# A change to a kernel

A Trainium2 kernel in raw Bass. Each change is traced through the code before it is run; then its result is given, and at the end why.

## The inputs

From the reference program:

~~~python
D_MODEL = 1024
BATCH = 1
SEQ = 256
DEPTH = 1
N_MIXERS = 2
EPS = 1e-5
CONV_WIDTH = 31
CONF_INNER = D_MODEL
SSM_EXPAND = 2
D_INNER = SSM_EXPAND * D_MODEL
SSM_HEAD_DIM = 64
SSM_HEADS = D_INNER // SSM_HEAD_DIM
SSM_GROUPS = 8
SSM_STATE = 128
SSM_CONV = 4
SSD_CHUNK = 128
SSM_CONV_DIM = D_INNER + 2 * SSM_GROUPS * SSM_STATE
SSM_IN_WIDTH = 2 * D_INNER + 2 * SSM_GROUPS * SSM_STATE + SSM_HEADS
N_EXPERTS = 32
TOP_K = 4
D_FF = D_MODEL
SWIGLU_LIMIT = 7.0
SWIGLU_ALPHA = 1.702
MOE_BLOCK = 256
kernel_name = 'hybrid_conformer_mamba2_moe_adaln'
~~~

The reference program's inputs, by name, type and shape:

~~~text
x: float32 [1, 256, 1024]
c: float32 [1, 1024]
ada_w: float32 [1, 1024, 6144]
ada_b: float32 [1, 6144]
mix_norm_g: float32 [1, 1024]
ffn_norm_g: float32 [1, 1024]
conf_pw1_w: float32 [1, 1024, 2048]
conf_pw1_b: float32 [1, 2048]
conf_dw_w: float32 [1, 31, 1024]
conf_dw_b: float32 [1, 1024]
conf_ln_g: float32 [1, 1024]
conf_ln_b: float32 [1, 1024]
conf_pw2_w: float32 [1, 1024, 1024]
conf_pw2_b: float32 [1, 1024]
ssm_in_w: float32 [0, 1024, 6176]
ssm_conv_w: float32 [0, 4, 4096]
ssm_conv_b: float32 [0, 4096]
ssm_dt_bias: float32 [0, 32]
ssm_a_log: float32 [0, 32]
ssm_d: float32 [0, 32]
ssm_norm_g: float32 [0, 2048]
ssm_out_w: float32 [0, 2048, 1024]
router_w: float32 [1, 1024, 32]
router_b: float32 [1, 32]
exp_w1: float32 [1, 32, 1024, 2048]
exp_b1: float32 [1, 32, 2048]
exp_w2: float32 [1, 32, 1024, 1024]
exp_b2: float32 [1, 32, 1024]
final_norm_g: float32 [1024]
~~~

## The kernel

This version passes the check below. Parts that the changes do not touch are left out, as marked.

~~~python
from contextlib import ExitStack
import concourse.bass as bass
from concourse import mybir
F32 = mybir.dt.float32
BF16 = mybir.dt.bfloat16
I32 = mybir.dt.int32
U32 = mybir.dt.uint32
ALU = mybir.AluOpType
ACT = mybir.ActivationFunctionType
AX = mybir.AxisListType
P = 128
EPS = 1e-5
# ... lines 13 to 26 stand in the diff
    TAPS = dw_w.shape[1]
    PAD = TAPS - 1
# ... lines 29 to 37 stand in the diff
    for t in range(KT):
        stream += [("pw1", t), ("ada", KT + 2 * t), ("ada", KT + 2 * t + 1)]
    stream += [("pw2", q) for q in range(4)]
# ... lines 41 to 47 stand in the diff
            return ctx.enter_context(nc.sbuf_tensor(name, shape, dt))
        def sem(name):
            return ctx.enter_context(nc.semaphore(name))
        ring = sb("ring", [P, RING, 2048])
        xT = sb("xT", [P, KT, T])
        hT = sb("hT", [P, KT, T])
        acc = sb("acc", [P, TT, D])
        arena = sb("arena", [P, KT * (PAD + T) + KT * T])
        upad = arena[:, 0:KT * (PAD + T)].rearrange("p (k s) -> p k s", k=KT)
        conv = arena[:, KT * (PAD + T):].rearrange("p (k s) -> p k s", k=KT)
        hsplit = arena[:, 0:3 * TT * D // 2].bitcast(BF16).rearrange("p (a t d) -> p a t d", a=3, t=TT)
        scratch = sb("scratch", [P, KT, T])
# ... lines 60 to 66 stand in the diff
        onehot = sb("onehot", [P, 2, TT, P])
        onehotT = sb("onehotT", [P, 2, TT, P])
        vrow = onehot[:, 0, 0, :]
# ... lines 70 to 80 stand in the diff
        a1 = sb("a1", [P, KT])
        a2 = sb("a2", [P, KT])
# ... lines 83 to 88 stand in the diff
        mean_of = sb("mean_of", [P, P])
# ... lines 90 to 96 stand in the diff
        gateT = logT
        logit = sb("logit", [P, TT, E])
# ... lines 99 to 106 left out
        hits, gates4 = (flat[:, at:at + TT * TOP_K * E].rearrange("p (t k e) -> p t k e", t=TT, k=TOP_K)
                        for at in (D, D + TT * TOP_K * E))
# ... lines 109 to 140 stand in the diff
        used = sem("chunks_used")
        s_const, s_const_v = sem("const_ready"), sem("const_v_ready")
        p_vec, p_dw, p_x, v_vec, v_dw = sem("vec_turned"), sem("dw_turned"), sem("x_turned"), sem("vcol_ready"), sem("dwcol_ready")
        v_xa, v_xv, s_sq, p_st, s_root, s_rstd = (sem(n) for n in
            ("xT_by_act", "xT_by_dve", "squares_ready", "stat_ready", "root_ready", "rstd_ready"))
        s_cact, s_cwide, s_b1f, s_acc_free = sem("cact_ready"), sem("cwide_ready"), sem("b1_split"), sem("acc_free")
# ... lines 147 to 154 left out
        s_negm, s_prob, s_mask, p_pos, s_tab = sem("negmax_ready"), sem("prob_ready"), sem("mask_ready"), sem("pos_done"), sem("tables_ready")
        s_gate, p_gT, s_gT, p_g2, s_b2g, p_b2, p_x2, s_x2c = (sem(n) for n in
            ("gate_ready", "gate_turned", "gateT_ready", "g2_spread", "b2g_ready", "b2_done", "x2_turned", "x2_copied"))
        dve = sem("vector_steps")
        pool_s = sem("gpsimd_steps")
        sel_ready, xg_done, xg_ready, oT_done, oT_ready = (sem(n) for n in
            ("select_ready", "gathered", "xg_ready", "onehot_turned", "onehotT_ready"))
        g_clamped, sig_ready, act_ready, aT_done, aT_ready = (sem(n) for n in
            ("g_clamped", "sigmoid_ready", "act_ready", "act_turned", "actT_ready"))
# ... lines 164 to 176 stand in the diff
                sp.dma_start(vrow[at:at + k, :], v.rearrange("(r b) -> r b", b=P)).then_inc(s_vec, 16)
            sp.dma_start(acc[:, :, :], x[0].rearrange("(t p) d -> p t d", p=P)).then_inc(s_x, 16)
# ... lines 179 to 192 left out
            for n, (what, k) in enumerate(stream):
# ... lines 194 to 196 left out
                if what == "ada":
                    src = ada_w[0, (k % KT) * P:(k % KT + 1) * P, k // KT * 2048:(k // KT + 1) * 2048]
                elif what == "pw1":
                    dst = dst.rearrange("p (h k n) -> p h k n", h=2, k=KT)
                    src = pw1_v[:, :, :, k * P:(k + 1) * P]
                else:
                    dst = dst.rearrange("p (k n) -> p k n", k=KT)
                    src = pw2_v[:, :, k * 256:(k + 1) * 256]
# ... lines 205 to 232 stand in the diff
            sp.wait_ge(s_out, 16 * TT)
        @block.gpsimd
        def _(pool):
            n = [0]
            def step(ins):
                n[0] += 1
                ins.then_inc(pool_s, 1)
# ... lines 240 to 243 left out
            pool.affine_select(out=ident[:, :], in_=ident[:, :], compare_op=ALU.not_equal, fill=1.0,
                               base=0, pattern=[[-1, P]], channel_multiplier=1).then_inc(s_const, 1)
            for r in range(2):
                pool.affine_select(out=pick[:, r, :], in_=pick[:, r, :], compare_op=ALU.not_equal, fill=1.0,
# ... lines 248 to 254 stand in the diff
            for b in range(4):
                t, d0 = b // 2, (b % 2) * 512
# ... lines 257 to 260 left out
        def _(a):
            n = [0]
            def step(ins):
                n[0] += 1
                ins.then_inc(act_s, 1)
                return n[0]
# ... lines 267 to 351 left out
            for t in range(TT):
                a.activation(prob[:, t, :], top[:, t, 0:TOP_K], ACT.Exp, bias=negm[:, t:t + 1],
                             accum_out=psum4[:, t:t + 1]).then_inc(s_prob, 1)
            for b in range(4):
                t, d0 = b // 2, (b % 2) * 512
                a.wait_ge(p_h2, b + 1)
# ... lines 358 to 400 stand in the diff
                             bias=eps[:, 0:1]).then_inc(s_fr, 1)
        @block.vector
        def _(v):
            n = [0]
            def step(ins):
                n[0] += 1
                ins.then_inc(dve, 1)
                return n[0]
            def link(ins):
                v.wait_ge(dve, step(ins))
            step(v.memset(ones_bf[:, :], 1.0))
            step(v.memset(mean_of[:, :], 1.0 / D))
            step(v.memset(slot[:, :, :], -1.0))
# ... lines 414 to 426 stand in the diff
            v.tensor_copy(dwcol[:, :], bank[1][:, 0:KT * TAPS]).then_inc(v_dw, 1)
            for b in range(2):
                v.wait_ge(p_x, b + 3)
                v.tensor_copy(xT[:, 4 + 2 * b:6 + 2 * b, :],
                              bank[4 + b][:, :].rearrange("p (k s) -> p k s", k=2)).then_inc(v_xv, 1)
# ... lines 432 to 513 left out
            for q in range(4):
                v.tensor_tensor(conv[:, 2 * q:2 * q + 2, :], conv[:, 2 * q:2 * q + 2, :],
                                over_tiles(rstd, 2), ALU.mult).then_inc(s_nrm, 1)
# ... lines 517 to 527 stand in the diff
            v.wait_ge(s_x2, KT)
            rstd_out(3)
            for q in range(4):
                v.tensor_tensor(hT[:, 2 * q:2 * q + 2, :], xT[:, 2 * q:2 * q + 2, :],
                                over_tiles(rstd, 2), ALU.mult).then_inc(s_n2, 1)
                k = 2 * q + 1
                v.wait_ge(s_n2, q + 1)
                v.tensor_scalar(hT[:, k, :], hT[:, k, :], a2[:, k:k + 1], modcol[:, 1, 8 + k:9 + k],
# ... lines 536 to 542 stand in the diff
            v.wait_ge(p_log2, 1)
            link(v.tensor_copy(logit[:, :, :], bank[7][:, 0:TT * E].rearrange("p (t e) -> p t e", t=TT)))
# ... lines 545 to 547 left out
            v.tensor_scalar(negm[:, :], top[:, :, 0], -1.0, None, ALU.mult).then_inc(s_negm, 1)
# ... lines 549 to 567 left out
            v.tensor_reduce(gate[:, :, 1:E + 1], gates4[:, :, :, :].rearrange("p t k e -> p t e k"), AX.X,
                            ALU.add).then_inc(s_gate, 1)
            v.wait_ge(p_pos, 1)
# ... lines 571 to 596 stand in the diff
                v.wait_ge(s_hi, b + 1)
                if b >= 2:
                    v.wait_ge(s_lo, b - 1)
                v.tensor_tensor(rest[b % 2], bank[1 + b][:, :], hsplit[:, 0, t, d0:d0 + 512], ALU.subtract
                                ).then_inc(s_rest, 1)
                take_b2(b)
# ... lines 603 to 689 stand in the diff
                v.reciprocal(frstd[:, t:t + 1], fin[:, t:t + 1]).then_inc(s_ff, 1)
                v.wait_ge(s_ff, t + 1)
                v.scalar_tensor_tensor(out=acc[:, t, :], in0=acc[:, t, :], scalar=frstd[:, t:t + 1], in1=fng,
                                       op0=ALU.mult, op1=ALU.mult).then_inc(s_fin, 1)
# ... lines 694 to 700 stand in the diff
            for k in range(KT):
                ins = tr(bank[1][:, k * TAPS:(k + 1) * TAPS], dwrow[:, k * P:(k + 1) * P], ident[0:TAPS, 0:TAPS])
# ... lines 703 to 834 left out
            pe.wait_ge(s_b2g, 1)
            for b in range(4):
# ... lines 837 to 949 stand in the diff
def kernel(**inputs):
# ... lines 951 to 963 left out
~~~

## The check

Each version is built for the chip and then run in the instruction-level simulator with its race detector on. The run must end, and the outputs must be finite and agree with the reference within bounds. A version can fail by a data race, a semaphore race, a deadlock, NaN or inf, wrong values, a read of memory that it has not written, or a refusal by the build. The simulator fills memory that was never written with NaN and refuses most reads of bytes that still belong to an earlier tile. The race detector takes semaphore waits and drains, with what follows from them, as order. Queue order serves between TensorE's matmuls and transposes, except in the row-tile case below; on another engine it does not order a compute instruction's write after an earlier compute instruction's read, whatever the distance. It also counts as data races, when nothing orders them, two engines on one PSUM bank and 32-partition quadrant, reads included; two matmuls from different row tiles of one tiling mode into one bank and quadrant; and two Pool instructions in which different Q7 cores both read or both write the same 16 partitions, the cores being counted from each operand's start partition. A wait on an engine's compute instruction covers its earlier compute instructions. Most reads of SBUF or PSUM bytes last written under another tensor's name are refused, padding included.

## Change 1, to the kernel above

~~~diff
--- before.py
+++ after.py
@@ -13,14 +13,14 @@
 LIMIT = 7.0
 ALPHA = 1.702
 TOP_K = 4
-SLOTS = 64
-RING = 16
-UNROLL = 4
+NARROW = 64
+WIDE = 128
+RING = 12
+UNROLL = 2
 PE_TAPS = 6
 DIAGS = 2 * PE_TAPS
 def build_trunk(nc, x, c, ada_w, ada_b, mix_g, ffn_g, pw1_w, pw1_b, dw_w, dw_b, ln_g, ln_b,
-                pw2_w, pw2_b, router_w, router_b, exp_w1, exp_b1, exp_w2, exp_b2, final_g, out,
-                capacity=SLOTS):
+                pw2_w, pw2_b, router_w, router_b, exp_w1, exp_b1, exp_w2, exp_b2, final_g, out):
     T, D = x.shape[1], x.shape[2]
     E = router_w.shape[2]
     F = exp_w2.shape[2]
@@ -29,9 +29,7 @@
     KT = D // P
     TT = T // P
     H = F // 2
-    NB = T // SLOTS
-    CAND = E * (NB - 1)
-    EXTRA = 16
+    EXTRA = 8
     NCH = 12
     GROUPS = 3
     stream = [("ada", k) for k in range(KT)]
@@ -41,7 +39,7 @@
     number = {what: n for n, what in enumerate(stream)}
     CH_EXP = len(stream)
     ITEMS = E + EXTRA
-    assert CAND == 96 and E == 32 and T == 256 and D == 1024 and (UNROLL * NCH) % RING == 0
+    assert E == 32 and T == 2 * WIDE and D == 1024 and NCH == RING and CH_EXP % RING == 0
     ctx = ExitStack()
     with ctx:
         def sb(name, shape, dt=F32):
@@ -60,7 +58,7 @@
         flat = scratch[:, :, :].rearrange("p k s -> p (k s)")
         diag = flat[:, 0:DIAGS * P].rearrange("p (n c) -> p n c", n=DIAGS)
         convb = flat[:, DIAGS * P:DIAGS * P + T]
-        g_lim, u_lim, sig, act = (flat[:, n * H:(n + 1) * H] for n in range(4))
+        g_lim, u_lim = ([flat[:, (2 * n + h) * H:(2 * n + h + 1) * H] for h in range(2)] for n in range(2))
         b2g = flat[0:E, 0:D]
         rest = [flat[:, (2 + n) * H:(3 + n) * H] for n in range(2)]
         glu = sb("glu", [P, 2, T])
@@ -70,11 +68,12 @@
         root, rstd = (onehotT[:, n, :, :].rearrange("p t c -> p (t c)") for n in range(2))
         vcol = sb("vcol", [P, 120])
         dwcol = sb("dwcol", [P, KT * TAPS])
-        xg = sb("xg", [P, 2, KT, SLOTS])
-        dwrow = xg[:, :, :, :].rearrange("p a k s -> p (a k s)")[0:TAPS, :]
-        actT = sb("actT", [P, 4, P])
-        modrow = actT[:, :, :].rearrange("p q c -> p (q c)")
-        ysb = sb("ysb", [P, H])
+        xg = sb("xg", [P, 2, KT, WIDE])
+        dwrow = xg[:, :, :, :].rearrange("p a k s -> p (a k s)")[0:TAPS, 0:D]
+        act = sb("act", [P, F])
+        actT = sb("actT", [P, 8, P])
+        modrow = actT[:, 0:4, :].rearrange("p q c -> p (q c)")
+        ysb = sb("ysb", [P, 2, H])
         cact = sb("cact", [P, KT])
         cwide = sb("cwide", [P, KT, 32])
         modcol = sb("modcol", [P, GROUPS, 16])
@@ -83,6 +82,7 @@
         g1b = sb("g1b", [P, KT])
         b1s = sb("b1s", [3 * E, 2 * F], BF16)
         g2half = sb("g2half", [P, H])
+        g2full = sb("g2full", [P, D])
         rw = sb("rw", [P, KT, E])
         rb = sb("rb", [E, 1])
         ident = sb("ident", [P, P])
@@ -90,7 +90,8 @@
         ones_bf = sb("ones_bf", [P, P], BF16)
         before = sb("before", [P, P], BF16)
         pick = sb("pick", [P, 2, P])
-        iota_s = sb("iota_s", [P, 2, SLOTS])
+        iota_n = sb("iota_n", [P, 2, NARROW])
+        iota_w = sb("iota_w", [P, WIDE])
         iota_e = sb("iota_e", [P, E])
         eps = sb("eps", [P, 1])
         logT = sb("logT", [E, T])
@@ -109,32 +110,31 @@
         mask = sb("mask", [P, TT, E])
         mask_bf = sb("mask_bf", [P, TT, E], BF16)
         most = sb("most", [P, 1])
-        flag = sb("flag", [P, 1], I32)
+        over = sb("over", [P, E])
+        wide = sb("wide", [P, E + 2], I32)
+        extras = sb("extras", [P, 1], I32)
         slot = sb("slot", [P, TT, ITEMS + 1])
         gate = sb("gate", [P, TT, ITEMS + 1])
         bsel = sb("bsel", [3 * E, ITEMS + 1], BF16)
-        onehot_bf = sb("onehot_bf", [P, 2, TT, SLOTS], BF16)
-        bias_of = sb("bias_of", [3 * E, 2, SLOTS], BF16)
+        onehot_bf = sb("onehot_bf", [P, 2, TT, WIDE], BF16)
+        bias_of = sb("bias_of", [3 * E, 2, WIDE], BF16)
         ssq = sb("ssq", [P, TT])
         fin = sb("fin", [P, TT])
         frstd = sb("frstd", [P, TT])
-        m3 = glu[:, :, CAND:CAND + CAND // 2].bitcast(BF16)
-        t3 = glu[:, :, 0:CAND].rearrange("p t (b e) -> p t b e", e=E)
-        t3T = cwide[0:CAND, :, :].rearrange("p k c -> p (k c)")
-        thr = sb("thr", [CAND, 1])
-        filled = sb("filled", [CAND, 1])
-        filled_bf = sb("filled_bf", [CAND, 1], BF16)
-        rank = g1b[0:CAND, 0:1]
-        take = sb("take", [CAND, EXTRA])
-        take_bf = a1[0:CAND, :].bitcast(BF16)
-        rep = glu[0:CAND, 0, 160:160 + CAND // 2].bitcast(BF16).rearrange("p (b e) -> p b e", e=E)
-        ecol = glu[0:CAND, 1, 160:160 + E]
-        enum = g1b[0:CAND, 1:2]
-        eidx = modcol[0:1, 0, :].bitcast(I32)
+        filled = sb("filled", [E, 1])
+        filled_bf = sb("filled_bf", [E, 1], BF16)
+        rank = sb("rank", [E, 1])
+        take = sb("take", [E, EXTRA])
+        take_bf = sb("take_bf", [E, EXTRA], BF16)
+        rep3 = sb("rep3", [E, 3, E], BF16)
+        enum = sb("enum", [E, 1])
+        picked = sb("picked", [E, E])
+        eidx = sb("eidx", [1, EXTRA], I32)
+        t2 = sb("t2", [P, TT, E])
+        t2T = sb("t2T", [E, T])
         fng = xT[:, 0:4, :].rearrange("p k s -> p (k s)")
         bank = [ctx.enter_context(nc.psum_tensor(f"bank{n}", [P, 512], F32)) for n in range(8)]
-        G_PS, U_PS, Y_PS, X_PS, A_PS, O_PS = bank[0:6]
-        S_PS = bank[6:8]
+        S_PS = [bank[6:8], bank[4:6]]
         s_x, s_vec, s_dw, s_b1 = sem("x_in"), sem("vec_in"), sem("dw_in"), sem("b1_in")
         s_rw, s_g2b, s_fng, s_out = sem("rw_in"), sem("late_in"), sem("fng_in"), sem("out_done")
         landed = [sem(f"landed{n}") for n in range(RING)]
@@ -164,13 +164,21 @@
         y_ready, sc_done, acc_done, u_clamped, mid_act = (sem(n) for n in
             ("y_ready", "scattered", "accumulated", "u_clamped", "glu_product"))
         x_p, x_v, x_sp = sem("extra_pe"), sem("extra_dve"), sem("extra_experts")
-        s_ssq, s_fr, s_fin, s_ff = sem("sumsq_ready"), sem("final_root"), sem("final_scaled"), sem("final_rstd")
+        s_sum, s_ssq, s_fr, s_fin, s_ff = sem("sum_ready"), sem("sumsq_ready"), sem("final_root"), sem("final_scaled"), sem("final_rstd")
         block = ctx.enter_context(nc.Block())
         C0, MG, FG, PB1, DB, LG, LB, PB2, AB = 0, 8, 16, 24, 40, 48, 56, 64, 72
         def w_slot(n):
             return ring[:, n % RING, :]
         def chunk_in(n):
             return landed[n % RING], 16 * (n // RING + 1)
+        def widths(eng, it):
+            return [eng.value_load(wide[0:1, bass.ds(it * UNROLL + j, 1)], min_val=0, max_val=1)
+                    for j in range(UNROLL + 2)]
+        def either(eng, is_wide, emit):
+            with eng.If(is_wide > 0):
+                emit(True)
+            with eng.Else():
+                emit(False)
         @block.sync
         def _(sp):
             def row(v, at, k):
@@ -205,28 +213,25 @@
                 sp.dma_start(dst, src).then_inc(landed[n % RING], 16)
             w1_rows = exp_w1[0].rearrange("e (k p) n -> e k p n", p=P)
             w2_rows = exp_w2[0].rearrange("e (q a p) n -> e q p a n", p=P, a=2)
-            def expert(it, j, e):
+            def expert(i, e):
                 for q in range(NCH):
-                    n = CH_EXP + j * NCH + q
-                    sp.wait_ge(used, it * (UNROLL * NCH) + (n - RING + 1))
+                    sp.wait_ge(used, i * NCH + (CH_EXP + q - RING + 1))
                     if q < KT:
-                        sp.dma_start(w_slot(n), w1_rows[bass.ds(e, 1), q, :, :].rearrange("e p n -> (e p) n")
-                                     ).then_inc(landed[n % RING], 16)
+                        dst = w_slot(q)
+                        src = w1_rows[bass.ds(e, 1), q, :, :].rearrange("e p n -> (e p) n")
                     else:
-                        sp.dma_start(w_slot(n).rearrange("p (a n) -> p a n", a=2),
-                                     w2_rows[bass.ds(e, 1), q - KT, :, :, :].rearrange("e p a n -> (e p) a n")
-                                     ).then_inc(landed[n % RING], 16)
-            with sp.Fori(0, E // UNROLL) as it:
-                for j in range(UNROLL):
-                    expert(it, j, it * UNROLL + j)
+                        dst = w_slot(q).rearrange("p (a n) -> p a n", a=2)
+                        src = w2_rows[bass.ds(e, 1), q - KT, :, :, :].rearrange("e p a n -> (e p) a n")
+                    sp.dma_start(dst, src).then_inc(landed[q], 16)
+            with sp.Fori(0, E) as e:
+                expert(e, e)
             sp.wait_ge(s_tab, 1)
-            more = sp.value_load(flag[0:1, 0:1], min_val=0, max_val=1)
+            more = sp.value_load(extras[0:1, 0:1], min_val=0, max_val=EXTRA)
             with sp.If(more > 0):
                 sp.wait_ge(x_sp, 1)
-                with sp.Fori(E // UNROLL, ITEMS // UNROLL) as it:
-                    for j in range(UNROLL):
-                        e = sp.value_load(eidx[0:1, bass.ds(it * UNROLL + (j - E), 1)], min_val=0, max_val=E - 1)
-                        expert(it, j, e)
+                with sp.Fori(0, more) as i:
+                    e = sp.value_load(eidx[0:1, bass.ds(i, 1)], min_val=0, max_val=E - 1)
+                    expert(i + E, e)
             for t in range(TT):
                 sp.wait_ge(s_fin, t + 1)
                 sp.dma_start(out[0, t * P:(t + 1) * P, :], acc[:, t, :]).then_inc(s_out, 16)
@@ -248,7 +253,9 @@
                                    base=-(64 + 32 * r), pattern=[[0, P]], channel_multiplier=1).then_inc(s_const, 1)
             pool.affine_select(out=before[:, :], in_=before[:, :], compare_op=ALU.is_gt, fill=0.0,
                                base=0, pattern=[[1, P]], channel_multiplier=-1).then_inc(s_const, 1)
-            pool.iota(iota_s[:, :, :], pattern=[[0, 2], [1, SLOTS]], base=0, channel_multiplier=0,
+            pool.iota(iota_w[:, :], pattern=[[1, WIDE]], base=0, channel_multiplier=0,
+                      allow_small_or_imprecise_dtypes=True).then_inc(s_const, 1)
+            pool.iota(iota_n[:, :, :], pattern=[[0, 2], [1, NARROW]], base=0, channel_multiplier=0,
                       allow_small_or_imprecise_dtypes=True).then_inc(s_const, 1)
             pool.iota(iota_e[:, :], pattern=[[1, E]], base=0, channel_multiplier=0,
                       allow_small_or_imprecise_dtypes=True).then_inc(s_const, 1)
@@ -358,43 +365,56 @@
                 a.activation(hsplit[:, 0, t, d0:d0 + 512], bank[1 + b][:, :], ACT.Copy).then_inc(s_hi, 1)
                 a.wait_ge(s_rest, b + 1)
                 a.activation(hsplit[:, 1, t, d0:d0 + 512], rest[b % 2], ACT.Copy).then_inc(s_mid, 1)
-            def xg_out(cnt, b):
+            def xg_out(cnt, b, w):
                 a.wait_ge(xg_done, cnt)
-                a.activation(xg[:, b, :, :], X_PS[:, :].rearrange("p (k s) -> p k s", k=KT),
-                             ACT.Copy).then_inc(xg_ready, 1)
+                if w:
+                    a.activation(xg[:, b, 0:4, :], bank[4][:, :].rearrange("p (k s) -> p k s", k=4), ACT.Copy)
+                    a.activation(xg[:, b, 4:8, :], bank[5][:, :].rearrange("p (k s) -> p k s", k=4),
+                                 ACT.Copy).then_inc(xg_ready, 1)
+                else:
+                    a.activation(xg[:, b, :, 0:NARROW], bank[4][:, :].rearrange("p (k s) -> p k s", k=KT),
+                                 ACT.Copy).then_inc(xg_ready, 1)
             def oT_out(cnt, b):
                 a.wait_ge(oT_done, cnt)
-                a.activation(onehotT[:, b, :, :], O_PS[:, 0:TT * P].rearrange("p (t s) -> p t s", t=TT),
+                a.activation(onehotT[:, b, :, :], bank[6][:, 0:TT * P].rearrange("p (t s) -> p t s", t=TT),
                              ACT.Copy).then_inc(oT_ready, 1)
-            def item(it, j, extra):
-                i = it * UNROLL
-                a.wait_ge(g_clamped, i + (j + 1))
-                a.activation(sig, g_lim, ACT.Sigmoid, scale=ALPHA).then_inc(sig_ready, 1)
-                xg_out(i + (j + 2 + extra), (j + 1) % 2)
-                oT_out(i + (j + 2 + extra), (j + 1) % 2)
-                a.wait_ge(aT_done, i + (j + 1))
-                a.activation(actT[:, :, :], A_PS[:, :].rearrange("p (q s) -> p q s", q=4),
-                             ACT.Copy).then_inc(aT_ready, 1)
-            xg_out(1, 0)
+            def sigmoids(i2, w):
+                c = H if w else H // 2
+                for h in range(2):
+                    a.wait_ge(g_clamped, i2 + (h + 1))
+                    a.activation(act[:, h * c:(h + 1) * c], g_lim[h][:, 0:c], ACT.Sigmoid,
+                                 scale=ALPHA).then_inc(sig_ready, 1)
+            def actT_out(i2, w):
+                q = 4 if w else 2
+                for h in range(2):
+                    a.wait_ge(aT_done, i2 + (h + 1))
+                    a.activation(actT[:, q * h:q * h + q, :],
+                                 bank[5 - h][:, 0:q * P].rearrange("p (q s) -> p q s", q=q),
+                                 ACT.Copy).then_inc(aT_ready, 1)
+            def item(it, j, ws):
+                i, i2 = it * UNROLL, it * (2 * UNROLL) + 2 * j
+                either(a, ws[j + 1], lambda w: sigmoids(i2, w))
+                either(a, ws[j + 2], lambda w: xg_out(i + (j + 2), 1 - j, w))
+                oT_out(i + (j + 2), 1 - j)
+                either(a, ws[j + 1], lambda w: actT_out(i2, w))
+            a.wait_ge(s_tab, 1)
+            w0 = a.value_load(wide[0:1, 1:2], min_val=0, max_val=1)
             oT_out(1, 0)
+            either(a, w0, lambda w: xg_out(1, 0, w))
             with a.Fori(0, E // UNROLL) as it:
+                ws = widths(a, it)
                 for j in range(UNROLL):
-                    item(it, j, 0)
-            a.wait_ge(s_tab, 1)
-            more = a.value_load(flag[0:1, 0:1], min_val=0, max_val=1)
-            def square_sums(count):
-                for t in range(TT):
-                    a.wait_ge(acc_done, 2 * count + 2 + t)
-                    a.activation(ring[:, t, 0:D], acc[:, t, :], ACT.Square, accum_out=ssq[:, t:t + 1]).then_inc(s_ssq, 1)
+                    item(it, j, ws)
+            more = a.value_load(extras[0:1, 0:1], min_val=0, max_val=EXTRA)
             with a.If(more > 0):
-                xg_out(E + 2, 0)
-                oT_out(E + 2, 0)
-                with a.Fori(E // UNROLL, ITEMS // UNROLL) as it:
-                    for j in range(UNROLL):
-                        item(it, j, 1)
-                square_sums(ITEMS)
-            with a.Else():
-                square_sums(E)
+                with a.Fori(0, more) as i:
+                    oT_out(i + (E + 2), 0)
+                    xg_out(i + (E + 2), 0, True)
+                    sigmoids(i * 2 + 2 * E, True)
+                    actT_out(i * 2 + 2 * E, True)
+            for t in range(TT):
+                a.wait_ge(s_sum, 1)
+                a.activation(ring[:, t, 0:D], acc[:, t, :], ACT.Square, accum_out=ssq[:, t:t + 1]).then_inc(s_ssq, 1)
             for t in range(TT):
                 a.wait_ge(s_ssq, t + 1)
                 a.activation(fin[:, t:t + 1], ssq[:, t:t + 1], ACT.Sqrt, scale=1.0 / D,
@@ -414,13 +434,12 @@
             step(v.memset(gate[:, :, :], 0.0))
             step(v.memset(bsel[:, :], 0.0))
             step(v.memset(upad[:, :, 0:PAD], 0.0))
-            v.memset(ysb[:, :], 0.0).then_inc(y_ready, 1)
-            for b in range(NB - 1):
-                step(v.memset(thr[E * b:E * b + E, :], float(capacity * (b + 1))))
+            v.memset(ysb[:, :, :], 0.0).then_inc(y_ready, 1)
+            step(v.memset(wide[:, :], 0))
             v.memset(eps[:, :], EPS).then_inc(s_const_v, 1)
             v.wait_ge(dve, n[0])
             v.wait_ge(s_const_v, 1)
-            v.wait_ge(s_const, 6)
+            v.wait_ge(s_const, 7)
             for b in range(3):
                 step(v.tensor_copy(bsel[E * b:E * b + E, 0:E], ident[0:E, 0:E]))
             v.wait_ge(p_dw, 1)
@@ -517,11 +536,11 @@
             v.wait_ge(p_g2, 1)
             v.wait_ge(s_g2b, 32)
             for r in range(2):
-                step(v.tensor_tensor(acc[:, 0, r * H:(r + 1) * H], bank[6 + r][:, :],
+                step(v.tensor_tensor(g2full[:, r * H:(r + 1) * H], bank[6 + r][:, :],
                                      acc[:, 0, r * H:(r + 1) * H], ALU.add))
             v.wait_ge(dve, n[0])
             for r in range(2):
-                step(v.tensor_copy(g2half[64 * r:64 * r + 64, :], acc[64 * r:64 * r + 64, 0, r * H:(r + 1) * H]))
+                step(v.tensor_copy(g2half[64 * r:64 * r + 64, :], g2full[64 * r:64 * r + 64, r * H:(r + 1) * H]))
             for m in range(KT):
                 v.wait_ge(s_y2, m + 1)
                 v.tensor_tensor(xT[:, m, :], xT[:, m, :], glu[:, m % 2, :], ALU.add).then_inc(s_x2, 1)
@@ -536,7 +555,7 @@
                                 ALU.mult, ALU.add).then_inc(s_h2, 1)
             v.wait_ge(s_n2, 4)
             step(v.memset(onehotT[:, 1, :, :], 0.0))
-            v.tensor_tensor(b2g, acc[0:E, 1, :], acc[0:E, 0, :], ALU.mult).then_inc(s_b2g, 1)
+            v.tensor_tensor(b2g, acc[0:E, 1, :], g2full[0:E, :], ALU.mult).then_inc(s_b2g, 1)
             v.wait_ge(p_log, 1)
             v.wait_ge(s_rw, 32)
             v.tensor_scalar(logT[:, :], bank[6][0:E, 0:T], rb[:, 0:1], None, ALU.add).then_inc(s_logT, 1)
@@ -571,26 +590,31 @@
             link(v.scalar_tensor_tensor(out=slot[:, :, 0:E], in0=bank[0][:, 0:TT * E].rearrange("p (t e) -> p t e", t=TT),
                                         scalar=1.0, in1=mask[:, :, :], op0=ALU.add, op1=ALU.mult))
             link(v.tensor_scalar(slot[:, :, 0:E], slot[:, :, 0:E], -1.0, None, ALU.add))
-            link(v.tensor_reduce(most[:, :], bank[0][:, TT * E:TT * E + E], AX.X, ALU.max))
-            v.tensor_scalar(flag[:, :], most[:, :], float(capacity), None, ALU.is_gt).then_inc(s_tab, 1)
-            def select(i, b, need):
-                if need is not None:
-                    v.wait_ge(used, need)
+            counts = bank[0][:, TT * E:TT * E + E]
+            step(v.tensor_scalar(wide[:, 1:E + 1], counts, float(NARROW), None, ALU.is_gt))
+            link(v.tensor_scalar(over[:, :], counts, float(WIDE), None, ALU.is_gt))
+            link(v.tensor_reduce(most[:, :], over[:, :], AX.X, ALU.add))
+            v.tensor_copy(extras[:, :], most[:, :]).then_inc(s_tab, 1)
+            v.wait_ge(s_tab, 1)
+            def select(i, b, w):
+                iota = iota_w[:, :] if w else iota_n[:, :, :].rearrange("p a s -> p (a s)")
+                m = WIDE if w else NARROW
                 for t in range(TT):
-                    v.tensor_scalar(onehot[:, b, t, :], iota_s[:, :, :].rearrange("p a s -> p (a s)"),
-                                    slot[:, t, bass.ds(i, 1)], None, ALU.is_equal).then_inc(sel_ready, 1)
-                    v.tensor_scalar(onehot_bf[:, b, t, :], iota_s[:, 0, :],
-                                    slot[:, t, bass.ds(i, 1)], None, ALU.is_equal).then_inc(sel_ready, 1)
-                v.tensor_copy(bias_of[:, b, :], bsel[:, bass.ds(i, 1)].to_broadcast([3 * E, SLOTS])
+                    v.tensor_scalar(onehot[:, b, t, :], iota, slot[:, t, bass.ds(i, 1)], None,
+                                    ALU.is_equal).then_inc(sel_ready, 1)
+                    v.tensor_scalar(onehot_bf[:, b, t, 0:m], iota[:, 0:m], slot[:, t, bass.ds(i, 1)], None,
+                                    ALU.is_equal).then_inc(sel_ready, 1)
+                v.tensor_copy(bias_of[:, b, 0:m], bsel[:, bass.ds(i, 1)].to_broadcast([3 * E, m])
                               ).then_inc(sel_ready, 1)
-            select(0, 0, None)
+            w0 = v.value_load(wide[0:1, 1:2], min_val=0, max_val=1)
+            either(v, w0, lambda w: select(0, 0, w))
             v.wait_ge(p_gT, 1)
             v.tensor_copy(gateT[:, :], bank[5][0:E, 0:T]).then_inc(s_gT, 1)
             def take_b2(b):
                 t, d0 = b // 2, (b % 2) * 512
                 v.wait_ge(p_b2, b + 1)
                 v.wait_ge(s_x2c, b + 1)
-                ins = v.tensor_tensor(acc[:, t, d0:d0 + 512], acc[:, t, d0:d0 + 512], S_PS[b % 2][:, :], ALU.add)
+                ins = v.tensor_tensor(acc[:, t, d0:d0 + 512], acc[:, t, d0:d0 + 512], bank[6 + b % 2][:, :], ALU.add)
                 ins.then_inc(s_b2r if b < 3 else acc_done, 1)
             for b in range(4):
                 t, d0 = b // 2, (b % 2) * 512
@@ -603,87 +627,100 @@
             def accumulate(i2, i, t):
                 v.wait_ge(sc_done, i2 + t + 1)
                 for r in range(2):
-                    ins = v.scalar_tensor_tensor(out=acc[:, t, r * H:(r + 1) * H], in0=S_PS[r][:, :],
+                    ins = v.scalar_tensor_tensor(out=acc[:, t, r * H:(r + 1) * H], in0=S_PS[t][r][:, :],
                                                  scalar=gate[:, t, bass.ds(i, 1)],
                                                  in1=acc[:, t, r * H:(r + 1) * H], op0=ALU.mult, op1=ALU.add)
                 ins.then_inc(acc_done, 1)
-            def item(it, j):
-                i = it * UNROLL
+            def activations(i2, w):
+                c = H if w else H // 2
+                for h in range(2):
+                    g_ps, u_ps = (bank[2 * h + n][:, :] if w else bank[n][:, h * c:(h + 1) * c] for n in range(2))
+                    v.tensor_scalar(g_lim[h][:, 0:c], g_ps, LIMIT, None, ALU.min).then_inc(g_clamped, 1)
+                    v.tensor_scalar(u_lim[h][:, 0:c], u_ps, LIMIT, -LIMIT, ALU.min, ALU.max).then_inc(u_clamped, 1)
+                for h in range(2):
+                    v.wait_ge(u_clamped, i2 + (h + 1))
+                    v.wait_ge(g_clamped, i2 + (h + 1))
+                    v.scalar_tensor_tensor(out=u_lim[h][:, 0:c], in0=u_lim[h][:, 0:c], scalar=1.0,
+                                           in1=g_lim[h][:, 0:c], op0=ALU.add, op1=ALU.mult).then_inc(mid_act, 1)
+                for h in range(2):
+                    v.wait_ge(mid_act, i2 + (h + 1))
+                    v.wait_ge(sig_ready, i2 + (h + 1))
+                    v.tensor_tensor(act[:, h * c:(h + 1) * c], act[:, h * c:(h + 1) * c], u_lim[h][:, 0:c],
+                                    ALU.mult).then_inc(act_ready, 1)
+            def y_out(w):
+                if w:
+                    v.tensor_tensor(ysb[:, 0, :], bank[2][:, :], g2full[:, 0:H], ALU.mult)
+                    v.tensor_tensor(ysb[:, 1, :], bank[3][:, :], g2full[:, H:], ALU.mult).then_inc(y_ready, 1)
+                else:
+                    v.tensor_tensor(ysb[:, 0, :], bank[2][:, :], g2half[:, :], ALU.mult).then_inc(y_ready, 1)
+            def item(it, j, ws):
+                i, i2 = it * UNROLL, it * (2 * UNROLL) + 2 * j
                 ch = it * (UNROLL * NCH) + (CH_EXP + NCH * j)
-                select(i + (j + 1), (j + 1) % 2, ch - 4)
+                v.wait_ge(used, ch - 4)
+                either(v, ws[j + 2], lambda w: select(i + (j + 1), 1 - j, w))
+                for t in range(TT):
+                    accumulate(i2, i + j, t)
                 v.wait_ge(used, ch + KT)
-                v.tensor_scalar(g_lim, G_PS[:, :], LIMIT, None, ALU.min).then_inc(g_clamped, 1)
-                v.tensor_scalar(u_lim, U_PS[:, :], LIMIT, -LIMIT, ALU.min, ALU.max).then_inc(u_clamped, 1)
-                v.wait_ge(u_clamped, i + (j + 1))
-                v.wait_ge(g_clamped, i + (j + 1))
-                v.scalar_tensor_tensor(out=u_lim, in0=u_lim, scalar=1.0, in1=g_lim, op0=ALU.add,
-                                       op1=ALU.mult).then_inc(mid_act, 1)
-                v.wait_ge(mid_act, i + (j + 1))
-                v.wait_ge(sig_ready, i + (j + 1))
-                v.tensor_tensor(act, u_lim, sig, ALU.mult).then_inc(act_ready, 1)
-                for t in range(TT):
-                    accumulate(it * (2 * UNROLL) + 2 * j, i + j, t)
+                either(v, ws[j + 1], lambda w: activations(i2, w))
                 v.wait_ge(used, ch + NCH)
-                v.tensor_tensor(ysb[:, :], Y_PS[:, :], g2half[:, :], ALU.mult).then_inc(y_ready, 1)
+                either(v, ws[j + 1], y_out)
             v.wait_ge(dve, n[0])
             v.wait_ge(acc_done, 1)
             with v.Fori(0, E // UNROLL) as it:
+                ws = widths(v, it)
                 for j in range(UNROLL):
-                    item(it, j)
-            v.wait_ge(s_tab, 1)
-            more = v.value_load(flag[0:1, 0:1], min_val=0, max_val=1)
-            def last(count):
-                for t in range(TT):
-                    accumulate(2 * count, count, t)
+                    item(it, j, ws)
+            for t in range(TT):
+                accumulate(2 * E, E, t)
+            more = v.value_load(extras[0:1, 0:1], min_val=0, max_val=EXTRA)
             with v.If(more > 0):
                 k = [0]
                 def xlink(ins):
                     k[0] += 1
                     ins.then_inc(x_v, 1)
                     v.wait_ge(x_v, k[0])
-                v.wait_ge(xg_ready, E + 1)
-                v.wait_ge(oT_ready, E + 1)
-                xlink(v.tensor_copy(m3[:, :, :].rearrange("p t (b e) -> p t b e", e=E),
-                                    mask_bf[:, :, :].unsqueeze(2).to_broadcast([P, TT, NB - 1, E])))
+                v.wait_ge(y_ready, E + 1)
+                xlink(v.tensor_copy(rep3[:, :, :], ident[0:E, 0:E].unsqueeze(1).to_broadcast([E, 3, E])))
                 v.wait_ge(x_p, 1)
-                xlink(v.tensor_tensor(filled[:, :], X_PS[0:CAND, 0:1], thr[:, :], ALU.is_gt))
+                xlink(v.tensor_scalar(filled[:, :], bank[0][0:E, 0:1], float(WIDE), None, ALU.is_gt))
                 xlink(v.tensor_copy(filled_bf[:, :], filled[:, :]))
                 v.wait_ge(x_p, 2)
-                xlink(v.tensor_copy(rank[:, :], X_PS[0:CAND, 0:1]))
-                xlink(v.tensor_scalar(take[:, :], iota_e[0:CAND, 0:EXTRA], rank[:, 0:1], filled[:, 0:1],
+                xlink(v.tensor_copy(rank[:, :], bank[1][0:E, 0:1]))
+                xlink(v.tensor_scalar(take[:, :], iota_e[0:E, 0:EXTRA], rank[:, 0:1], filled[:, 0:1],
                                       ALU.is_equal, ALU.mult))
                 xlink(v.tensor_copy(take_bf[:, :], take[:, :]))
-                xlink(v.tensor_copy(rep[:, :, :], bsel[:, 0:E].unsqueeze(1).to_broadcast([CAND, 3, E])))
-                xlink(v.tensor_tensor(ecol, bsel[:, 0:E], iota_e[0:CAND, :], ALU.mult))
-                xlink(v.tensor_reduce(enum[:, :], ecol, AX.X, ALU.add))
+                xlink(v.tensor_tensor(picked[:, :], ident[0:E, 0:E], iota_e[0:E, :], ALU.mult))
+                xlink(v.tensor_reduce(enum[:, :], picked[:, :], AX.X, ALU.add))
                 v.wait_ge(x_p, 3)
-                xlink(v.tensor_copy(bsel[:, E:E + EXTRA], X_PS[0:CAND, 0:EXTRA]))
+                xlink(v.tensor_copy(bsel[:, E:E + EXTRA], bank[2][0:3 * E, 0:EXTRA]))
                 v.wait_ge(x_p, 4)
-                v.tensor_copy(eidx, O_PS[0:1, 0:EXTRA]).then_inc(x_sp, 1)
+                v.tensor_copy(eidx[:, :], bank[3][0:1, 0:EXTRA]).then_inc(x_sp, 1)
                 v.wait_ge(x_sp, 1)
-                for b in range(NB - 1):
-                    xlink(v.tensor_scalar(t3[:, :, b, :], slot[:, :, 0:E], float(1 - capacity * (b + 1)), None,
-                                          ALU.add))
+                xlink(v.tensor_scalar(t2[:, :, :], slot[:, :, 0:E], float(1 - WIDE), None, ALU.add))
                 v.wait_ge(x_p, 5)
-                xlink(v.tensor_copy(t3T, O_PS[0:CAND, 0:T]))
+                xlink(v.tensor_copy(t2T[:, :], bank[0][0:E, 0:T]))
                 v.wait_ge(x_p, 6)
                 xlink(v.tensor_scalar(slot[:, :, E:E + EXTRA],
-                                      X_PS[:, 0:TT * EXTRA].rearrange("p (t s) -> p t s", t=TT), -1.0, None,
+                                      bank[1][:, 0:TT * EXTRA].rearrange("p (t s) -> p t s", t=TT), -1.0, None,
                                       ALU.add))
-                xlink(v.tensor_copy(t3[:, :, :, :], gate[:, :, 1:E + 1].unsqueeze(2)
-                                    .to_broadcast([P, TT, NB - 1, E])))
                 v.wait_ge(x_p, 7)
-                xlink(v.tensor_copy(t3T, O_PS[0:CAND, 0:T]))
+                xlink(v.tensor_copy(t2T[:, :], bank[0][0:E, 0:T]))
                 v.wait_ge(x_p, 8)
                 xlink(v.tensor_copy(gate[:, :, E + 1:E + 1 + EXTRA],
-                                    X_PS[:, 0:TT * EXTRA].rearrange("p (t s) -> p t s", t=TT)))
-                select(E, 0, CH_EXP + E * NCH - 4)
-                with v.Fori(E // UNROLL, ITEMS // UNROLL) as it:
-                    for j in range(UNROLL):
-                        item(it, j)
-                last(ITEMS)
+                                    bank[1][:, 0:TT * EXTRA].rearrange("p (t s) -> p t s", t=TT)))
+                with v.Fori(0, more) as i:
+                    v.wait_ge(acc_done, i * 2 + (2 * E + 1))
+                    select(i + E, 0, True)
+                    v.wait_ge(used, i * NCH + (CH_EXP + E * NCH + KT))
+                    activations(i * 2 + 2 * E, True)
+                    v.wait_ge(used, i * NCH + (CH_EXP + E * NCH + NCH))
+                    y_out(True)
+                    for t in range(TT):
+                        accumulate(i * 2 + (2 * E + 2), i + (E + 1), t)
+                    v.wait_ge(acc_done, i * 2 + (2 * E + 5))
             with v.Else():
-                last(E)
+                v.wait_ge(acc_done, 2 * E + 3)
+            v.tensor_copy(most[:, :], eps[:, :]).then_inc(s_sum, 1)
             v.wait_ge(s_fng, 16)
             for t in range(TT):
                 v.wait_ge(s_fr, t + 1)
@@ -694,7 +731,7 @@
         @block.tensor
         def _(pe):
             mm, tr = pe.matmul, pe.transpose
-            pe.wait_ge(s_const, 6)
+            pe.wait_ge(s_const, 7)
             pe.wait_ge(s_vec, 16 * 9)
             tr(bank[0][:, 0:120], vrow[0:120, :], ident[0:120, 0:120]).then_inc(p_vec, 1)
             pe.wait_ge(s_dw, 16)
@@ -837,113 +874,146 @@
                 t, d0 = b // 2, (b % 2) * 512
                 if b >= 2:
                     pe.wait_ge(s_b2r, b - 1)
-                mm(S_PS[b % 2][:, :], gateT[:, t * P:(t + 1) * P], b2g[:, d0:d0 + 512],
+                mm(bank[6 + b % 2][:, :], gateT[:, t * P:(t + 1) * P], b2g[:, d0:d0 + 512],
                    start=True, stop=True).then_inc(p_b2, 1)
             def turn_onehot(b):
                 for t in range(TT):
-                    ins = tr(O_PS[:, t * P:(t + 1) * P], onehot[:, b, t, :], ident[:, :])
+                    ins = tr(bank[6][:, t * P:(t + 1) * P], onehot[:, b, t, :], ident[:, :])
                 ins.then_inc(oT_done, 1)
-            def gather(b, selected):
-                pe.wait_ge(sel_ready, selected)
+            def gather(b, w):
+                m = WIDE if w else NARROW
+                per = 512 // m
                 for k in range(KT):
                     for part in range(3):
                         for t in range(TT):
-                            ins = mm(X_PS[:, k * SLOTS:(k + 1) * SLOTS], hsplit[:, part, t, k * P:(k + 1) * P],
-                                     onehot_bf[:, b, t, :], start=(part == 0 and t == 0),
-                                     stop=(part == 2 and t == TT - 1))
+                            ins = mm(bank[4 + k // per][:, k % per * m:(k % per + 1) * m],
+                                     hsplit[:, part, t, k * P:(k + 1) * P], onehot_bf[:, b, t, 0:m],
+                                     start=(part == 0 and t == 0), stop=(part == 2 and t == TT - 1))
                 ins.then_inc(xg_done, 1)
-            def scatter(b, t):
-                for r in range(2):
-                    ins = mm(S_PS[r][:, :], onehotT[64 * r:64 * r + 64, b, t, :], ysb[64 * r:64 * r + 64, :],
-                             start=True, stop=True)
-                ins.then_inc(sc_done, 1)
-            def item(it, j, extra):
-                i, b = it * UNROLL, j % 2
-                def arrived(q):
-                    n = CH_EXP + j * NCH + q
-                    pe.wait_ge(landed[n % RING], it * (16 * UNROLL * NCH // RING) + 16 * (n // RING + 1))
-                    return w_slot(n)
-                pe.wait_ge(xg_ready, i + (j + 1 + extra))
-                for bk, c0 in ((G_PS, 0), (U_PS, F)):
+            def scatter(b, w):
+                for t in range(TT):
+                    for r in range(2):
+                        if w:
+                            ins = mm(S_PS[t][r][:, :], onehotT[:, b, t, :], ysb[:, r, :], start=True, stop=True)
+                        else:
+                            ins = mm(S_PS[t][r][:, :], onehotT[64 * r:64 * r + 64, b, t, :],
+                                     ysb[64 * r:64 * r + 64, 0, :], start=True, stop=True)
+                    ins.then_inc(sc_done, 1)
+            def arrived(i, q):
+                pe.wait_ge(landed[q], i * 16 + 16 * (CH_EXP // RING + 1))
+                return w_slot(q)
+            def up_bias(b, w):
+                for n in range(2):
                     for h in range(2):
-                        mm(bk[64 * h:64 * h + 64, :], bias_of[:, b, :], b1s[:, c0 + h * H:c0 + (h + 1) * H],
+                        m, dst = (WIDE, bank[2 * h + n][:, :]) if w else (NARROW, bank[n][64 * h:64 * h + 64, :])
+                        mm(dst, bias_of[:, b, 0:m], b1s[:, n * F + h * H:n * F + (h + 1) * H],
                            start=True, stop=False)
-                for k in range(KT):
-                    w = arrived(k)
-                    for bk, c0 in ((G_PS, 0), (U_PS, F)):
+            def up(i, b, w, ks):
+                for k in ks:
+                    wk = arrived(i, k)
+                    for n in range(2):
                         for h in range(2):
-                            ins = mm(bk[64 * h:64 * h + 64, :], xg[:, b, k, :], w[:, c0 + h * H:c0 + (h + 1) * H],
+                            m, dst = (WIDE, bank[2 * h + n][:, :]) if w else (NARROW, bank[n][64 * h:64 * h + 64, :])
+                            ins = mm(dst, xg[:, b, k, 0:m], wk[:, n * F + h * H:n * F + (h + 1) * H],
                                      start=False, stop=(k == KT - 1))
                     ins.then_inc(used, 1)
-                pe.wait_ge(oT_ready, i + (j + 1 + extra))
-                pe.wait_ge(y_ready, i + (j + 1))
-                pe.wait_ge(acc_done, it * (2 * UNROLL) + (2 * j + 1))
-                scatter(1 - b, 0)
-                gather(1 - b, it * (5 * UNROLL) + 5 * (j + 2 + extra))
-                pe.wait_ge(acc_done, it * (2 * UNROLL) + (2 * j + 2))
-                scatter(1 - b, 1)
+            def down(i, i2, w):
+                q = 4 if w else 2
+                for h in range(2):
+                    pe.wait_ge(act_ready, i2 + (h + 1))
+                    for n in range(q):
+                        ins = tr(bank[5 - h][:, n * P:(n + 1) * P], act[:, (h * q + n) * P:(h * q + n + 1) * P],
+                                 ident[:, :])
+                    ins.then_inc(aT_done, 1)
+                pe.wait_ge(aT_ready, i2 + 1)
+                for f in range(KT):
+                    if f == q:
+                        pe.wait_ge(aT_ready, i2 + 2)
+                    wk = arrived(i, KT + f // 2) if f % 2 == 0 else wk
+                    for r in range(2):
+                        if w:
+                            dst, lhsT = bank[2 + r][:, :], actT[:, f, :]
+                        else:
+                            dst, lhsT = bank[2][64 * r:64 * r + 64, :], actT[:, f % 4, 64 * (f // 4):64 * (f // 4) + 64]
+                        ins = mm(dst, lhsT, wk[:, f % 2 * D + r * H:f % 2 * D + (r + 1) * H],
+                                 start=(f == 0), stop=(f == KT - 1))
+                    if f % 2:
+                        ins.then_inc(used, 1)
+            def item(it, j, ws):
+                i, i2, b = it * UNROLL, it * (2 * UNROLL) + 2 * j, j
+                i = i + j
+                pe.wait_ge(xg_ready, i + 1)
+                pe.wait_ge(oT_ready, i + 1)
+                def first(w):
+                    if w:
+                        pe.wait_ge(y_ready, i + 1)
+                    up_bias(b, w)
+                    up(i, b, w, range(2))
+                either(pe, ws[j + 1], first)
+                pe.wait_ge(y_ready, i + 1)
+                pe.wait_ge(acc_done, i2 + 1)
+                either(pe, ws[j], lambda w: scatter(1 - b, w))
+                either(pe, ws[j + 1], lambda w: up(i, b, w, range(2, KT)))
+                pe.wait_ge(sel_ready, i * 5 + 10)
+                pe.wait_ge(acc_done, i2 + 3)
+                either(pe, ws[j + 2], lambda w: gather(1 - b, w))
                 turn_onehot(1 - b)
-                pe.wait_ge(act_ready, i + (j + 1))
-                for q in range(4):
-                    ins = tr(A_PS[:, q * P:(q + 1) * P], act[:, q * P:(q + 1) * P], ident[:, :])
-                ins.then_inc(aT_done, 1)
-                pe.wait_ge(aT_ready, i + (j + 1))
-                for q in range(4):
-                    w = arrived(KT + q)
-                    for f in (2 * q, 2 * q + 1):
-                        for r in range(2):
-                            ins = mm(Y_PS[64 * r:64 * r + 64, :], actT[:, f % 4, 64 * (f // 4):64 * (f // 4) + 64],
-                                     w[:, (f % 2) * D + r * H:(f % 2) * D + (r + 1) * H],
-                                     start=(f == 0), stop=(f == 7))
-                    ins.then_inc(used, 1)
-            def scatter_last(count, extra):
-                pe.wait_ge(oT_ready, count + 1 + extra)
-                pe.wait_ge(y_ready, count + 1)
-                for t in range(TT):
-                    pe.wait_ge(acc_done, 2 * count + 1 + t)
-                    scatter(1, t)
+                pe.wait_ge(xg_ready, i + 2)
+                either(pe, ws[j + 1], lambda w: down(i, i2, w))
+            pe.wait_ge(s_tab, 1)
+            w0 = pe.value_load(wide[0:1, 1:2], min_val=0, max_val=1)
             pe.wait_ge(sel_ready, 5)
+            pe.wait_ge(acc_done, 1)
             turn_onehot(0)
             pe.wait_ge(s_lo, 4)
-            gather(0, 5)
+            either(pe, w0, lambda w: gather(0, w))
             with pe.Fori(0, E // UNROLL) as it:
+                ws = widths(pe, it)
                 for j in range(UNROLL):
-                    item(it, j, 0)
-            pe.wait_ge(s_tab, 1)
-            more = pe.value_load(flag[0:1, 0:1], min_val=0, max_val=1)
+                    item(it, j, ws)
+            wl = pe.value_load(wide[0:1, E:E + 1], min_val=0, max_val=1)
+            pe.wait_ge(y_ready, E + 1)
+            pe.wait_ge(oT_ready, E + 1)
+            pe.wait_ge(xg_ready, E + 1)
+            pe.wait_ge(acc_done, 2 * E + 1)
+            either(pe, wl, lambda w: scatter(1, w))
+            more = pe.value_load(extras[0:1, 0:1], min_val=0, max_val=EXTRA)
             with pe.If(more > 0):
                 pe.wait_ge(x_v, 1)
                 for t in range(TT):
-                    ins = mm(X_PS[0:CAND, 0:1], m3[:, t, :], ones_bf[:, 0:1], start=(t == 0), stop=(t == TT - 1))
+                    ins = mm(bank[0][0:E, 0:1], mask_bf[:, t, :], ones_bf[:, 0:1], start=(t == 0), stop=(t == TT - 1))
                 ins.then_inc(x_p, 1)
                 pe.wait_ge(x_v, 3)
-                mm(X_PS[0:CAND, 0:1], before[0:CAND, 0:CAND], filled_bf[:, :], start=True, stop=True).then_inc(x_p, 1)
-                pe.wait_ge(x_v, 7)
-                mm(X_PS[0:CAND, 0:EXTRA], rep[:, :, :].rearrange("p b e -> p (b e)"), take_bf[:, :],
+                mm(bank[1][0:E, 0:1], before[0:E, 0:E], filled_bf[:, :], start=True, stop=True).then_inc(x_p, 1)
+                pe.wait_ge(x_v, 6)
+                mm(bank[2][0:3 * E, 0:EXTRA], rep3[:, :, :].rearrange("p b e -> p (b e)"), take_bf[:, :],
                    start=True, stop=True).then_inc(x_p, 1)
-                pe.wait_ge(x_v, 9)
-                mm(O_PS[0:1, 0:EXTRA], enum[:, :], take[:, :], start=True, stop=True).then_inc(x_p, 1)
-                for turned, stored in ((13, 14), (16, 17)):
+                pe.wait_ge(x_v, 8)
+                mm(bank[3][0:1, 0:EXTRA], enum[:, :], take[:, :], start=True, stop=True).then_inc(x_p, 1)
+                for turned, src in ((10, t2[:, :, :]), (12, gate[:, :, 1:E + 1])):
                     pe.wait_ge(x_v, turned)
                     for t in range(TT):
-                        ins = tr(O_PS[0:CAND, t * P:(t + 1) * P], t3[:, t, :, :].rearrange("p b e -> p (b e)"),
-                                 ident[:, :])
+                        ins = tr(bank[0][0:E, t * P:(t + 1) * P], src[:, t, :], ident[:, :])
                     ins.then_inc(x_p, 1)
-                    pe.wait_ge(x_v, stored)
+                    pe.wait_ge(x_v, turned + 1)
                     for t in range(TT):
-                        ins = mm(X_PS[:, t * EXTRA:(t + 1) * EXTRA], t3T[:, t * P:(t + 1) * P], take[:, :],
+                        ins = mm(bank[1][:, t * EXTRA:(t + 1) * EXTRA], t2T[:, t * P:(t + 1) * P], take[:, :],
                                  start=True, stop=True)
                     ins.then_inc(x_p, 1)
-                pe.wait_ge(x_v, 18)
-                pe.wait_ge(sel_ready, 5 * (E + 2))
-                turn_onehot(0)
-                gather(0, 5 * (E + 2))
-                with pe.Fori(E // UNROLL, ITEMS // UNROLL) as it:
-                    for j in range(UNROLL):
-                        item(it, j, 1)
-                scatter_last(ITEMS, 1)
-            with pe.Else():
-                scatter_last(E, 0)
+                pe.wait_ge(x_v, 14)
+                with pe.Fori(0, more) as i:
+                    pe.wait_ge(sel_ready, i * 5 + 5 * (E + 2))
+                    pe.wait_ge(acc_done, i * 2 + (2 * E + 3))
+                    turn_onehot(0)
+                    gather(0, True)
+                    pe.wait_ge(xg_ready, i + (E + 2))
+                    pe.wait_ge(y_ready, i + (E + 1))
+                    up_bias(0, True)
+                    up(i + E, 0, True, range(KT))
+                    down(i + E, i * 2 + 2 * E, True)
+                    pe.wait_ge(y_ready, i + (E + 2))
+                    pe.wait_ge(oT_ready, i + (E + 2))
+                    scatter(0, True)
 _INS = ["x", "c", "ada_w", "ada_b", "mix_norm_g", "ffn_norm_g", "conf_pw1_w", "conf_pw1_b", "conf_dw_w",
         "conf_dw_b", "conf_ln_g", "conf_ln_b", "conf_pw2_w", "conf_pw2_b", "router_w", "router_b",
         "exp_w1", "exp_b1", "exp_w2", "exp_b2", "final_norm_g"]
~~~

### Trace

1. Hunks, in order.
 - Constants: NARROW 64, WIDE 128, RING 16→12, UNROLL 4→2; `capacity` goes; EXTRA 16→8; new assert.
 - Tensors: `xg` 128 slots wide; `act` its own [P, F]; `actT` 8 blocks; `ysb` [P, 2, H]; new `g2full`, `iota_n`, `iota_w`, `over`, `wide`, `extras`, `t2`, `t2T`; overflow scratch no longer aliased. `S_PS` is banks 6,7 and 4,5.
 - Helpers `widths`, `either`; semaphore `s_sum`.
 - SP: one expert per trip, slot q for chunk q. Pool: one more iota, so `s_const` reaches 7.
 - ACT, DVE, PE: each item has a narrow and a wide body chosen by `wide[...]`; overflow loops run `more` trips; squares follow `s_sum`.

2. Ring. The stream has 8 + 24 + 4 = 36 chunks, so CH_EXP = 36, 36 % 12 = 0 and the assert holds. For expert 0, q = 0, SP waits `used` ≥ 0 + 36 + 0 - 12 + 1 = 25, meaning chunk 24, the last in slot 0, is used. PE waits `landed[q]` ≥ 16·(36//12 + 1) = 64; three earlier fills gave 48. Expert 31 waits 31·16 + 64 = 560 against 16·(3 + 32) = 560. The counts fit. The PE lines that use the stream are left out, so in-order use with depth 12 is not shown.

3. Space. `ring` drops 4·2048·4 = 32 KiB per partition. Growth: `xg` 4, `act` 4, `actT` 2, `ysb` 2, `g2full` 4 KiB, `t2T` 1 KiB, and some small ones, about 19 KiB. The total falls. `dwrow` takes 0:D of 2048 flattened columns and `modrow` four blocks, so both shapes hold.

4. Is every `wide` index written? The memset covers 34 columns; the later write covers 1..32. `widths` reads 2·it + j for j 0..3, at most 33. Entry 0 and entry 33 stay 0, the dummies before expert 0 and after 31. With expert i at `wide[i+1]`, `ws[j]` is the previous expert, `ws[j+1]` this one, `ws[j+2]` the next. `scatter` uses ws[j], `up`, `activations`, `down` and `y_out` ws[j+1], `select`, `gather` and `xg_out` ws[j+2]: consistent across engines. The memset is fenced by `v.wait_ge(dve, n[0])`, the loads by `s_tab`. The `link` on `over` waits for the `wide` step as well.

5. Prologue banks. The turned one-hot moved to bank 6, used last by the b2 products. PE waits `acc_done` 1, the last `take_b2`, which also follows the `gateT` read of bank 5. `gather(0)` writes bank 4 (and 5), read earlier for b = 3; the `s_rest` read comes before `take_b2(3)` on DVE, and `s_lo` 4 covers the ACT side as far as its printed uses show. Banks 0 to 3 are reused after these.

6. First trip, it = 0, j = 0. PE waits `xg_ready` 1, `oT_ready` 1; does two up chunks; `y_ready` 1 comes from the `ysb` memset, `acc_done` 1 is met. Scatter of buffer 1 reads onehotT buffer 1, zeroed by DVE, and a zero `ysb[:, 0, :]`, into banks 6,7 then 4,5. Bank 6 was read by `oT_out`, covered by `oT_ready`; bank 4 by `xg_out`, covered by `xg_ready`. DVE: `used` ≥ 32, `select(1, 1)` gives `sel_ready` 10; `accumulate` waits `sc_done` 1, 2 and scales by `gate[:, t, 0]` = 0. `acc_done` becomes 3, which PE awaits with i2+3 before `gather` writes banks 4,5 and the turn writes 6. Closed.

7. Do transposes into 5 and 4 strike the `xg_out` read? PE waits `xg_ready` i+2 before `down`. ACT reaches it after the sigmoids, which need `g_clamped`, which needs `used` ch+8 = 44, raised before that wait. No cycle. ACT order xg, oT, actT matches PE order gather, turn, transpose. The next scatter into 4,5 follows both `aT_ready` waits.

8. Banks 0 to 3. Wide `up_bias` writes 0..3; `first` waits `y_ready` i+1, so the previous product in 2,3 is read. Narrow writes only 0,1, whose clamps precede `act_ready`, awaited in the previous `down`. `down` writes 2,3 after `act_ready` i2+2, past the clamp reads. A narrow `down` into bank 2 also follows the y wait. Closed.

9. Row tiles. Narrow scatter r = 0 goes to 6 and 4, r = 1 to 7 and 5, so two row tiles never meet in one bank; later full-height writes there follow an `acc_done` wait. The Trainium skill forbids two row tiles of one tiling mode in one bank and quadrant at the same time; this layout avoids it.

10. SBUF reuse. `select` at item i overwrites buffer 1-b; its last reader is `up_bias` of item i-1, covered by `used` ≥ ch-4. `u_lim` is rewritten after `used` ch+8, past the previous `act_ready`. `g_lim` waits on earlier `sig_ready` and `mid_act`. ACT overwrites `act` after `g_clamped`, which follows the transposes of the previous item. `ysb` is rewritten after `used` ch+12, past its scatter. Running sums in `acc` are ordered through PE: `acc_done` i2+1, then `sc_done`. `rest` is cleared through `s_lo` 4, `used`.

11. Values. Narrow `act` holds F half 0 in partitions 0..63 and half 1 above; blocks f%4 with column offset 64·(f//4) match, and `aT_ready` i2+2 is awaited at f = 2, the first block of the second transpose. Wide uses blocks f of 8, waiting at f = 4. Wide `ysb` multiplies D halves by `g2full`; narrow uses `g2half`. `b2g` now reads `g2full`, fenced by the dve wait. Wide gather puts four k per bank, each group finished before the next starts, so the cleared bits hurt nothing.

12. Middle and last. Item 16 (it 8, j 0): ch = 8·24 + 36 = 228 = 36 + 16·12; `sel_ready` 90 = 5·18. Item 31 gathers the dummy from slot column 32, which is -1, and ends with `acc_done` 65. The tail scatter uses buffer 1 and `wide[32]`, expert 31; DVE adds `gate` column 32 and `acc_done` is 67 = 2E+3.

13. Overflow. x_v runs 1 rep3, 3 filled_bf, 6 take_bf, 8 enum, 10 t2, 11 t2T, 12 slot, 13 t2T, 14 gate; PE waits on 1, 3, 6, 8, 10/11, 12/13, 14. At most 7 experts exceed 128 of 1024 picks, inside 8. Loop i = 0: `sel_ready` 5·34 = 170, `acc_done` 67, `xg_ready` 34 all agree. `Fori(0, more)` with a loaded bound is new; the lines do not show how the builder takes it.

14. Tail. `s_sum` comes after the last `acc_done` wait; `most` was last read before `s_tab`, awaited. ACT writes ring slots 0,1 only after PE has read them, through `sc_done`. `s_const` is now 1 + 2 + 1 + 3 = 7, as both waits ask.

15. Weighing. No race, starvation or wrong index was found. What stays open is the builder's handling of conditionals within loops and register bounds, and the left-out stream code at ring depth 12. The riskiest new access is the shared use of banks 4 and 5 by gather, transposes and scatter; `pe.wait_ge(xg_ready, i + 2)`, `pe.wait_ge(acc_done, i2 + 3)` and the `aT_ready` waits close it. The forecast is a pass.

Verdict before the run: it passes the check (chance of passing: 77 in 100).

### Result

The version passed the check.

## Why change 1 passed

A near version failed with a data race:

~~~text
RaceCondition: Single-core race (core 0)
WRITE(most) without proper synchronization with prior op WRITE(most) which is DVE instruction #950, but this WRITE is only synchronized with DVE instructions through #949.
Prior Instruction I-1967 : DVE TensorCopy out=[dt.float32@most_set:[[1, 128], [1, 1]]] in=[dt.float32@eps_set:[[1, 128], [1, 1]]]  update:S[sum_ready]++1
Current Instruction I-1968 : DVE TensorCopy out=[dt.float32@most_set:[[1, 128], [1, 1]]] in=[dt.float32@eps_set:[[1, 128], [1, 1]]]  update:S[sum_ready]++1
~~~

From that version to this one:

~~~diff
--- before.py
+++ after.py
@@ -414,5 +414,5 @@
                     actT_out(i * 2 + 2 * E, True)
             for t in range(TT):
-                a.wait_ge(s_sum, t + 1)
+                a.wait_ge(s_sum, 1)
                 a.activation(ring[:, t, 0:D], acc[:, t, :], ACT.Square, accum_out=ssq[:, t:t + 1]).then_inc(s_ssq, 1)
             for t in range(TT):
@@ -721,6 +721,5 @@
             with v.Else():
                 v.wait_ge(acc_done, 2 * E + 3)
-            for t in range(TT):
-                v.tensor_copy(most[:, :], eps[:, :]).then_inc(s_sum, 1)
+            v.tensor_copy(most[:, :], eps[:, :]).then_inc(s_sum, 1)
             v.wait_ge(s_fng, 16)
             for t in range(TT):
~~~

The near version broke at the hand-over from the running sums to the squares. ACT now waits `a.wait_ge(s_sum, 1)` before it reads `acc`. On the DVE queue, both `If` paths end the sums with a wait before the marker: `v.wait_ge(acc_done, 2 * E + 3)`, that is 67, without overflow, or `v.wait_ge(acc_done, i * 2 + (2 * E + 5))` in each overflow trip. One `v.tensor_copy(most[:, :], eps[:, :]).then_inc(s_sum, 1)` then raises `s_sum`, and one increment serves both squares. `most` was last read by the copy into `extras`, and `v.wait_ge(s_tab, 1)` orders that read before the marker.

The near version wrote `most` once per `t`, with no wait between. Its message names that pair, I-1967 and I-1968, both DVE writes of `most`, the second "only synchronized with DVE instructions through #949" while the first is #950. The deciding rule comes from the message: the detector does not take DVE queue order as ordering a second write issued right after a first. Removing the loop leaves one write, and `a.wait_ge(s_sum, 1)` matches the one increment. The bank and item-loop orders were traced through `xg_ready`, `aT_ready` and `acc_done`. The kernel before the change had no such marker: ACT waited on `acc_done` itself.

On a chip. No chip run of this version is shown, and a pass in the simulator leaves that open.

The trace in hindsight. The forecast was right. Step 14 decided the tail: it placed `s_sum` after the last `acc_done` wait and ordered the old read of `most` through `s_tab`. It did not remark that a second marker write would race, which is what the near version shows. Recounts agree: `s_const` 7, expert 31 waiting 560, `acc_done` 65 then 67, `sel_ready` 170, at most 7 experts above 128. The result settles the doubts of steps 13 and 15 about `Fori(0, more)`, register bounds and conditionals in loops as far as the build goes. Steps 2 and 5 rested partly on left-out stream and `s_lo` lines; the passing run contradicts neither.

To carry over. When a small copy is added only to carry a semaphore increment, check that repeated copies to the same bytes on VectorE have a wait between them, or use one copy and let every consumer wait for its single increment.
